# A change to a kernel

A Trainium2 kernel in Tile. Each change is traced through the code before it is run; then its result is given, and at the end why.

## The reference

~~~python
import jax, jax.numpy as jnp
from jax import lax
import numpy as np
D_MODEL = 1024
BATCH = 1
SEQ = 2048
DEPTH = 1
HEAD_DIM = 64
N_HEADS_FOX = D_MODEL // (2 * HEAD_DIM)
N_HEADS_SB = D_MODEL // (2 * HEAD_DIM)
D_FOX = N_HEADS_FOX * HEAD_DIM
D_SB = N_HEADS_SB * HEAD_DIM
D_MIX = D_FOX + D_SB
N_IN = 3 * D_FOX + 3 * D_SB + N_HEADS_FOX
BLOCK_Q = 128
D_FF = int(round(8 * D_MODEL / 3 / 64)) * 64
CONV_WIDTH = 3
N_MOD = 6
EPS = 1e-6
kernel_name = 'hybrid_fox_stickbreaking_convffn_adaln'
def rms_norm(x, g):
    xf = x.astype(jnp.float32)
    y = xf * lax.rsqrt(jnp.mean(xf * xf, axis=-1, keepdims=True) + EPS)
    return (y * g.astype(jnp.float32)).astype(x.dtype)
def split_heads(t, n_heads):
    B, S, _ = t.shape
    return t.reshape(B, S, n_heads, HEAD_DIM).transpose(0, 2, 1, 3)
def head_rms_norm(o, g):
    B, H, S, Dh = o.shape
    o = o.transpose(0, 2, 1, 3)
    return rms_norm(o, g.reshape(H, Dh)).reshape(B, S, H * Dh)
def to_blocks(t):
    B, H, S = t.shape[:3]
    nb = S // BLOCK_Q
    t = t.reshape((B, H, nb, BLOCK_Q) + t.shape[3:])
    return jnp.moveaxis(t, 2, 0)
def from_blocks(t):
    nb, B, H, bq, Dh = t.shape
    return jnp.moveaxis(t, 0, 2).reshape(B, H, nb * bq, Dh)
def forgetting_attention(q, k, v, log_f):
    S = q.shape[2]
    scale = HEAD_DIM ** -0.5
    F = jnp.cumsum(log_f.astype(jnp.float32), axis=-1)
    kpos = jnp.arange(S)
    nb = S // BLOCK_Q
    def one_block(args):
        i, q_blk, F_blk = args
        qpos = i * BLOCK_Q + jnp.arange(BLOCK_Q)
        s = jnp.einsum('bhqd,bhkd->bhqk', q_blk, k, preferred_element_type=jnp.float32) * scale
        s = s + F_blk[..., None] - F[:, :, None, :]
        causal = kpos[None, :] <= qpos[:, None]
        s = jnp.where(causal, s, -jnp.inf)
        p = jax.nn.softmax(s, axis=-1)
        return jnp.einsum('bhqk,bhkd->bhqd', p.astype(v.dtype), v)
    out = lax.map(one_block, (jnp.arange(nb), to_blocks(q), to_blocks(F)))
    return from_blocks(out)
def stick_breaking_attention(q, k, v):
    S = q.shape[2]
    scale = HEAD_DIM ** -0.5
    kpos = jnp.arange(S)
    nb = S // BLOCK_Q
    def one_block(args):
        i, q_blk = args
        qpos = i * BLOCK_Q + jnp.arange(BLOCK_Q)
        z = jnp.einsum('bhqd,bhkd->bhqk', q_blk, k, preferred_element_type=jnp.float32) * scale
        strict = kpos[None, :] < qpos[:, None]
        log_one_minus_beta = jnp.where(strict, jax.nn.log_sigmoid(-z), 0.0)
        rest = lax.cumsum(log_one_minus_beta, axis=3, reverse=True) - log_one_minus_beta
        log_a = jax.nn.log_sigmoid(z) + rest
        a = jnp.where(strict, jnp.exp(log_a), 0.0)
        return jnp.einsum('bhqk,bhkd->bhqd', a.astype(v.dtype), v)
    out = lax.map(one_block, (jnp.arange(nb), to_blocks(q)))
    return from_blocks(out)
def causal_depthwise_conv(u, w, b):
    C = u.shape[-1]
    y = lax.conv_general_dilated(
        u, w.astype(u.dtype).reshape(CONV_WIDTH, 1, C),
        window_strides=(1,), padding=[(CONV_WIDTH - 1, 0)],
        dimension_numbers=('NWC', 'WIO', 'NWC'), feature_group_count=C)
    return y + b.astype(u.dtype)
def setup_inputs(seed: int = 0) -> dict:
    key = jax.random.key(seed)
    ks = jax.random.split(key, 16)
    L, D = DEPTH, D_MODEL
    f32 = jnp.float32
    def nrm(k, shape, s):
        return jax.random.normal(k, shape, f32) * s
    return {
        'x': nrm(ks[0], (BATCH, SEQ, D), 1.0),
        'c': nrm(ks[1], (BATCH, D), 1.0),
        'w_ada': nrm(ks[2], (L, D, N_MOD * D), D ** -0.5),
        'b_ada': nrm(ks[3], (L, N_MOD * D), 0.02),
        'g_attn': 1.0 + nrm(ks[4], (L, D), 0.02),
        'w_in': nrm(ks[5], (L, D, N_IN), D ** -0.5),
        'b_fgate': 2.0 + nrm(ks[6], (L, N_HEADS_FOX), 0.5),
        'g_out_fox': 1.0 + nrm(ks[7], (L, D_FOX), 0.02),
        'g_out_sb': 1.0 + nrm(ks[8], (L, D_SB), 0.02),
        'w_out': nrm(ks[9], (L, D_MIX, D), D_MIX ** -0.5),
        'g_mlp': 1.0 + nrm(ks[10], (L, D), 0.02),
        'w_up': nrm(ks[11], (L, D, 2 * D_FF), D ** -0.5),
        'conv_w': nrm(ks[12], (L, CONV_WIDTH, 2 * D_FF), CONV_WIDTH ** -0.5),
        'conv_b': nrm(ks[13], (L, 2 * D_FF), 0.02),
        'w_down': nrm(ks[14], (L, D_FF, D), D_FF ** -0.5),
        'g_final': 1.0 + nrm(ks[15], (D,), 0.02),
    }
def reference(x, c, w_ada, b_ada, g_attn, w_in, b_fgate, g_out_fox, g_out_sb, w_out,
              g_mlp, w_up, conv_w, conv_b, w_down, g_final):
    sizes = [D_FOX, D_FOX, D_FOX, D_SB, D_SB, D_SB]
    offsets = np.cumsum(sizes).tolist()
    for l in range(DEPTH):
        mod = jax.nn.silu(c) @ w_ada[l] + b_ada[l]
        shift_a, scale_a, gate_a, shift_m, scale_m, gate_m = [
            m[:, None, :] for m in jnp.split(mod, N_MOD, axis=-1)]
        h = rms_norm(x, g_attn[l]) * (1.0 + scale_a) + shift_a
        proj = h @ w_in[l]
        q_f, k_f, v_f, q_s, k_s, v_s, f_logit = jnp.split(proj, offsets, axis=-1)
        log_f = jax.nn.log_sigmoid((f_logit + b_fgate[l]).astype(jnp.float32))
        o_fox = forgetting_attention(split_heads(q_f, N_HEADS_FOX), split_heads(k_f, N_HEADS_FOX),
                                     split_heads(v_f, N_HEADS_FOX), log_f.transpose(0, 2, 1))
        o_sb = stick_breaking_attention(split_heads(q_s, N_HEADS_SB), split_heads(k_s, N_HEADS_SB),
                                        split_heads(v_s, N_HEADS_SB))
        mix = jnp.concatenate([head_rms_norm(o_fox, g_out_fox[l]),
                               head_rms_norm(o_sb, g_out_sb[l])], axis=-1)
        x = x + gate_a * (mix @ w_out[l])
        h = rms_norm(x, g_mlp[l]) * (1.0 + scale_m) + shift_m
        u = causal_depthwise_conv(h @ w_up[l], conv_w[l], conv_b[l])
        u_gate, u_val = jnp.split(u, 2, axis=-1)
        x = x + gate_m * ((jax.nn.silu(u_gate) * u_val) @ w_down[l])
    return rms_norm(x, g_final)
_drawn_inputs = setup_inputs
def setup_inputs(seed=0):
    import zlib
    import numpy as np
    out = dict(_drawn_inputs(seed))
    spreads = {}
    factors = {'g_attn': 4.805,
     'g_out_fox': 7.924,
     'g_out_sb': 7.462,
     'g_mlp': 4.529,
     'conv_b': 5.551,
     'g_final': 2.85}
    for name, (base, spread) in spreads.items():
        noise = np.random.default_rng([zlib.crc32(name.encode()), seed]).standard_normal(out[name].shape)
        drawn = base * np.exp(spread * noise) if base else spread * noise
        out[name] = __import__('jax').numpy.asarray(drawn.astype(out[name].dtype))
    for name, factor in factors.items():
        out[name] = (out[name] * factor).astype(out[name].dtype)
    return out
~~~

## The kernel

This version passes the check below. Parts that the changes do not touch are left out, as marked.

~~~python
from contextlib import ExitStack
import concourse.bass as bass
import concourse.tile as tile
from concourse import mybir
from concourse._compat import with_exitstack
from concourse.masks import make_identity
F32 = mybir.dt.float32
F32R = mybir.dt.float32r
BF16 = mybir.dt.bfloat16
AF = mybir.ActivationFunctionType
ALU = mybir.AluOpType
PSUM = bass.MemoryType.PSUM
DRAM = bass.MemoryType.DRAM
P = 128
S = 2048
D = 1024
KT = D // P
HD = 64
NH = 8
NPAIR = 8
TB = 512
NTB = S // TB
DFF = 2752
NFULL = DFF // P
REST = DFF - NFULL * P
EPS = 1e-6
BIG = 1e30
@with_exitstack
def kernel_body(ctx: ExitStack, tc: tile.TileContext, x, c, w_ada, b_ada, g_attn, w_in, b_fgate,
                      g_out_fox, g_out_sb, w_out, g_mlp, w_up, conv_w, conv_b, w_down, g_final, out):
    nc = tc.nc
    x, out = x[0], out[0]
    w_ada, w_in, w_out, w_up, conv_w, w_down = w_ada[0], w_in[0], w_out[0], w_up[0], conv_w[0], w_down[0]
    def f(t):
        return t.bitcast(F32)
    def split(hi, lo, src, lo_engine=None):
        nc.scalar.activation(hi, src, AF.Copy)
        (lo_engine or nc.gpsimd).tensor_sub(lo, src, f(hi))
    const = ctx.enter_context(tc.tile_pool(name="const", bufs=1))
    dram = ctx.enter_context(tc.tile_pool(name="dram", bufs=1, space=DRAM))
    hs = [[dram.tile([P, 2, TB], F32, name=f"hs{t}_{k}") for k in range(KT)] for t in range(NTB)]
    os_ = [[dram.tile([P, TB], F32, name=f"os{p}_{t}") for t in range(NTB)] for p in range(NPAIR)]
    h2s = [dram.tile([P, 2, 2 * TB], F32, name=f"h2s{k}") for k in range(KT)]
    wos = [dram.tile([P, 2, D], F32, name=f"wos{k}") for k in range(KT)]
    x1s = [dram.tile([P, D], F32, name=f"x1s{t}") for t in range(S // P)]
    zs = [dram.tile([NH, TB], F32, name=f"zs{t}") for t in range(NTB)]
    fs = dram.tile([NH, S], F32, name="fs")
    rstd = [dram.tile([2 * NPAIR, TB], F32, name=f"rstd{t}") for t in range(NTB)]
    gate_m = dram.tile([P, D], F32, name="gate_m")
    ident = const.tile([P, P], F32, name="ident")
    make_identity(nc, ident)
    identb = const.tile([P, P], BF16, name="identb")
    make_identity(nc, identb)
    ones = const.tile([P, P], F32, name="ones")
    nc.vector.memset(ones, 1.0)
    masks = {}
    for kind, base in (("sb", -1), ("fox", 0)):
        m = masks[kind] = const.tile([P, P], BF16, name=f"mask_{kind}")
        nc.vector.memset(m, 0.0)
        nc.gpsimd.affine_select(out=m, in_=m, pattern=[[-1, P]], base=base, channel_multiplier=1,
                                compare_op=ALU.is_ge, fill=BIG)
    headsel = const.tile([P, 2], F32, name="headsel")
    nc.vector.memset(headsel, 0.0)
    nc.vector.memset(headsel[0:HD, 0:1], 1.0)
    nc.vector.memset(headsel[HD:P, 1:2], 1.0)
    var = [const.tile([P, 4, 2 * NPAIR], F32, name=f"var{t}") for t in range(NTB)]
    epsc = const.tile([P, 1], F32, name="epsc")
    nc.vector.memset(epsc, EPS)
    cols = const.tile([P, P], F32, name="cols")
    conv = const.tile([P, 4, 2 * NFULL + 1], F32, name="conv")
    cs = const.tile([P, KT], F32, name="cs")
    mod_a = const.tile([P, 2, KT], F32, name="mod_a")
    mod_m = const.tile([P, 2, KT], F32, name="mod_m")
    wf = [const.tile([P, KT, NH], F32R, name=f"wf{i}") for i in range(2)]
    bf_c = const.tile([NH, 1], F32, name="bf_c")
    R_C, R_GA, R_GM, R_GF, R_GS, R_BA = 0, 8, 16, 24, 28, 32
    def rms_scale(pool, xts, tag):
        n = len(xts)
        ss = pool.tile([P, n], F32, name=f"ss_{tag}", bufs=4)
        junk = pool.tile([P, D], BF16, name=f"junk_{tag}", bufs=1)
        for i, xt in enumerate(xts):
            nc.scalar.activation(junk, xt, AF.Square, accum_out=ss[:, i:i + 1])
        nc.scalar.activation(ss, ss, AF.Sqrt, bias=epsc, scale=1.0 / D)
        nc.vector.reciprocal(ss, ss)
        return ss
    def modulate(pool, pst, xts, mod, dest, done, tag, lo_engine=None, affine_dve=False):
        r = rms_scale(pool, xts, tag)
        n = len(xts) * P
        for i, xt in enumerate(xts):
            nc.vector.tensor_scalar_mul(xt, xt, r[:, i:i + 1])
        yield
        hs_ = []
        for kt in range(KT):
            ps = pst()
            for i, xt in enumerate(xts):
                nc.tensor.transpose(ps[:, i * P:(i + 1) * P], xt[:, kt * P:(kt + 1) * P], ident)
            hf = pool.tile([P, n], F32, name=f"hf_{tag}", bufs=2)
            if affine_dve:
                nc.vector.tensor_scalar(hf, ps[:, :n], mod[:, 0, kt:kt + 1], mod[:, 1, kt:kt + 1], ALU.mult, ALU.add)
            else:
                nc.scalar.activation(hf, ps[:, :n], AF.Identity, scale=mod[:, 0, kt:kt + 1], bias=mod[:, 1, kt:kt + 1])
            h = dest(kt)
            split(h[:, 0], h[:, 1], hf, lo_engine)
            hs_.append(h)
            if kt:
                done(kt - 1, hs_[kt - 1])
            yield
        done(KT - 1, hs_[-1])
        yield
    def drain(g):
        for _ in g:
            pass
    def interleave(main, n, fillers):
        live = [[g, k, 0] for g, k in fillers if g is not None]
        for i, _ in enumerate(main):
            tick()
            for e in live:
                while e[2] < (i + 1) * e[1] / n:
                    e[2] += 1
                    if next(e[0], StopIteration) is StopIteration:
                        e[2] = 1 << 30
        for e in live:
            while e[2] < e[1] and next(e[0], StopIteration) is not StopIteration:
                e[2] += 1
    pools = {}
    def open_pool(name, side=None, space=None):
        st = pools[name] = ExitStack()
        kw = dict(space=space) if space is not None else {}
        return st.enter_context(tc.tile_pool(name=name, bufs=1, side=side, reuse_waits="tile", **kw))
    def close_pool(*names):
        for name in names:
            pools.pop(name).close()
    psb = open_pool("psb", space=PSUM)
    psa = open_pool("psa", side="right", space=PSUM)
    sl_ = open_pool("sl")
    sb = open_pool("sb", side="right")
    px = open_pool("px", side="right")
    sm = open_pool("mod", side="right")
    def bank(pool, tag, bufs):
        return pool.tile([P, 512], F32, name=f"ps_{tag}", tag=tag, bufs=bufs)
    pj = lambda: bank(psa, "pj", 2)
    qk = lambda: bank(psb, "qk", 2)
    pt = lambda: bank(psb, "pt", 3)
    pv = lambda: bank(psb, "pv", 1)
    def load_x(tb):
        xts = [px.tile([P, D], F32, name="xt", tag="xt", bufs=4) for _ in range(TB // P)]
        for i, xt in enumerate(xts):
            nc.sync.dma_start(xt, x[tb * TB + i * P:tb * TB + (i + 1) * P, :])
        return xts
    def h_tile():
        return sl_.tile([P, 2, TB], F32R, name="hp", bufs=10)
    def wide():
        return f(h_tile()).rearrange("p a n -> p (a n)")
    NR = R_BA + 6 * KT
    rows = sm.tile([NR, P], F32, name="rows")
# ... lines 156 to 158 left out
    b = pv()
    nc.tensor.transpose(b[:, :NR], rows, ident[:NR, :NR])
    nc.vector.tensor_copy(cols[:, :NR], b[:, :NR])
    nc.scalar.activation(cs, cols[:, R_C:R_C + KT], AF.Silu)
    acc = [pj(), pj(), qk(), qk()]
    wsum0 = sm.tile([P, D], F32, name="wsum0")
    for kt in range(KT):
        w = [wide() if kt < 5 else sm.tile([P, D], F32, name="wa", bufs=6) for _ in range(2)]
        for i in range(2):
            nc.sync.dma_start(w[i], w_ada[kt * P:(kt + 1) * P, i * D:(i + 1) * D])
        for g in range(2):
            nc.tensor.matmul(acc[g][0:1, :], cs[:, kt:kt + 1], w[0][:, g * 512:(g + 1) * 512],
                             start=kt == 0, stop=kt == KT - 1)
        if kt == 0:
            nc.vector.tensor_scalar_mul(wsum0, w[1], cs[:, 0:1])
        else:
            nc.vector.scalar_tensor_tensor(wsum0, w[1], cs[:, kt:kt + 1], wsum0, ALU.mult, ALU.add)
    for g in range(2):
        nc.tensor.matmul(acc[2 + g][0:1, :], ones[:, 0:1], wsum0[:, g * 512:(g + 1) * 512], start=True, stop=True)
    xt0 = load_x(0)
    row = sm.tile([1, 2 * D], F32, name="row")
    for g in range(4):
        if g % 2:
            nc.vector.tensor_copy(row[:, g * 512:(g + 1) * 512], acc[g][0:1, :])
        else:
            nc.scalar.activation(row[:, g * 512:(g + 1) * 512], acc[g][0:1, :], AF.Copy)
    row16 = sm.tile([2 * KT, P], F32, name="row16")
    nc.sync.dma_start(row16, row)
    b = pv()
    nc.tensor.transpose(b[:, :2 * KT], row16, ident[:2 * KT, :2 * KT])
    nc.vector.tensor_add(mod_a[:, 1], b[:, 0:KT], cols[:, R_BA:R_BA + KT])
    nc.vector.tensor_add(mod_a[:, 0], b[:, KT:2 * KT], cols[:, R_BA + KT:R_BA + 2 * KT])
    nc.vector.scalar_tensor_tensor(mod_a[:, 0], mod_a[:, 0], 1.0, cols[:, R_GA:R_GA + KT], ALU.add, ALU.mult)
    wfr = sm.tile([P, KT, NH], F32, name="wfr")
    nc.sync.dma_start(wfr, w_in[:, 6 * 512:6 * 512 + NH].rearrange("(k p) n -> p k n", p=P))
    split(wf[0], wf[1], wfr)
    nc.sync.dma_start(bf_c, b_fgate.rearrange("o n -> n o"))
    close_pool("mod")
    sx = open_pool("sx", side="right")
    def forget_sums():
        carry = 0.0
        for t in range(NTB):
            z = px.tile([NH, TB], F32, name="fz", tag="hf_a", bufs=2)
            e = px.tile([NH, TB], F32, name="fe", tag="z", bufs=2)
            nc.sync.dma_start(z, zs[t])
            nc.scalar.activation(e, z, AF.Abs)
            nc.scalar.activation(e, e, AF.Exp, scale=-1.0)
            nc.scalar.activation(e, e, AF.Ln, bias=1.0)
            nc.vector.scalar_tensor_tensor(e, z, 0.0, e, ALU.min, ALU.subtract)
            nc.vector.tensor_tensor_scan(z, e, e, carry, ALU.add, ALU.bypass)
            carry = px.tile([NH, 1], F32, name="carry", bufs=2)
            nc.vector.tensor_copy(carry, z[:, TB - 1:TB])
            nc.sync.dma_start(fs[:, t * TB:(t + 1) * TB], z)
    def load_w(kind, p):
        base = (0 if kind == "fox" else 3 * 512) + p * P
        tiles = []
        for kt in range(KT):
            raw = sl_.tile([P, 3, P], F32, name="wraw", bufs=2)
            nc.sync.dma_start(raw, w_in[kt * P:(kt + 1) * P, base:base + 1024 + P].rearrange(
                "p (a n) -> p a n", n=P)[:, 0:9:4, :])
            w = sl_.tile([P, 2, 3, P], F32R, name="w", bufs=8)
            split(w[:, 0], w[:, 1], raw, nc.vector if kind == "sb" else None)
            tiles.append(w)
        return tiles
    def accumulate(acc, n, w, h, kt):
        for i, (a, bb) in enumerate(((0, 0), (0, 1), (1, 0))):
            nc.tensor.matmul(acc, w[kt][:, a, n], h[:, bb], start=kt == 0 and i == 0, stop=kt == KT - 1 and i == 2)
    def finish_proj(aq, ak, w, hts, res):
        Q = sb.tile([P, 2, 2, TB], F32R, name="Q", bufs=2)
        K = sb.tile([P, 2, TB], F32R, name="K", bufs=5)
        V = sb.tile([P, 4, 2, P], F32R, name="V", bufs=5)
        q2 = sl_.tile([P, 2, TB], F32R, name="q2", bufs=2)
        k2 = sl_.tile([P, 2, TB], F32R, name="q2", bufs=2)
        nc.scalar.activation(q2[:, 0], aq, AF.Copy, scale=-HD ** -0.5)
        nc.vector.scalar_tensor_tensor(q2[:, 1], aq, -HD ** -0.5, f(q2[:, 0]), ALU.mult, ALU.subtract)
        for h in range(2):
            for r in range(2):
                nc.sync.dma_start(f(Q[r * HD:(r + 1) * HD, h]), f(q2[h * HD:(h + 1) * HD]))
        split(k2[:, 0], k2[:, 1], ak, nc.vector)
        for h in range(2):
            for r in range(2):
                nc.sync.dma_start(f(K[r * HD:(r + 1) * HD, h]), f(k2[h * HD:(h + 1) * HD, r]))
        yield
        av = pj()
        for kt in range(KT):
            accumulate(av, 2, w, hts[kt], kt)
            if kt % 2:
                yield
        vT = sl_.tile([P, TB], F32, name="vT", tag="f512", bufs=2)
        nc.scalar.activation(vT, av, AF.Copy)
        b = pt()
        for t in range(4):
            nc.tensor.transpose(b[:, t * P:(t + 1) * P], vT[:, t * P:(t + 1) * P], ident)
        bv = b.rearrange("p (t h d) -> p t h d", t=4, h=2)
        split(V[:, :, :, 0:HD], V[:, :, :, HD:P], bv, nc.vector)
        res.append((Q, K, V))
        yield
    def proj(tb, w, res):
        hts = []
        aq, ak = pj(), pj()
        for kt in range(KT):
            h = h_tile()
            nc.sync.dma_start(f(h), hs[tb][kt])
            hts.append(h)
            accumulate(aq, 0, w, h, kt)
            accumulate(ak, 1, w, h, kt)
            yield
        yield from finish_proj(aq, ak, w, hts, res)
    def norm_proj(tb, xts, w, res):
        aq, ak = pj(), pj()
        z = px.tile([NH, TB], F32, name="z", bufs=2)
        hts = []
        def done(kt, h):
            hts.append(h)
            nc.sync.dma_start(hs[tb][kt], f(h))
            b = pt()
            for i, (a, bb) in enumerate(((0, 0), (0, 1), (1, 0))):
                nc.tensor.matmul(b[0:NH], wf[a][:, kt], h[:, bb], start=i == 0, stop=i == 2)
            if kt == 0:
                nc.vector.tensor_scalar_add(z, b[0:NH], bf_c)
            else:
                nc.vector.tensor_add(z, b[0:NH], z)
            accumulate(aq, 0, w, h, kt)
            accumulate(ak, 1, w, h, kt)
        yield from modulate(px, pt, xts, mod_a, lambda kt: h_tile(), done, "a", nc.vector if tb == 0 else None, tb > 0)
        nc.sync.dma_start(zs[tb], z)
        yield from finish_proj(aq, ak, w, hts, res)
        if tb == NTB - 1:
            forget_sums()
    def logits(kind, cw, need, qcols, hl, Q, K, last):
        b = qk()
        nc.tensor.matmul(b[:, :cw], Q[:, hl, 0, qcols], K[:, hl, :cw], start=True, stop=False)
        nc.tensor.matmul(b[:, :cw], Q[:, hl, 1, qcols], K[:, hl, :cw], start=False, stop=not last)
        if last:
            nc.tensor.matmul(b[:, need - P:need], identb, masks[kind], start=False, stop=True)
        return b
    def weighted(o, kts, blk, V, hl, first, last, diag, dve_hi=False):
        b = pt()
        at = sb.tile([P, 2, 2 * 2 * P], F32R, name="at", bufs=3)
        order = [(1, 0), (0, 0), (0, 1), (1, 1)]
        for i, (kk, qi) in enumerate(order):
            if not (diag and i == 0):
                nc.tensor.transpose(b[:, i * P:(i + 1) * P], blk(kts[kk], qi), ident)
# ... lines 302 to 309 left out
        for kk, kt in enumerate(kts):
            for w in range(2):
                rhs = at[:, w].rearrange("p (s q) -> p s q", q=P)[:, 0:4:3, :] if kk else at[:, w, P:3 * P]
                nc.tensor.matmul(o[:, 0:2 * P], V[kt // 4][:, kt % 4, hl, :], rhs,
                                 start=first and kk == 0 and w == 0, stop=last and kk == 1 and w == 1)
    def sb_head(j, qc, hl, Q, K, V, o):
        n = (2 * j + 2 + 3) // 4
        right = [None, None]
        for ch in range(n - 1, -1, -1):
            at = []
            for qi in range(2):
                need = min(512, (2 * j + qi + 1) * P - ch * 512)
                b = logits("sb", max(need, 2 * P), need, slice((qc + qi) * P, (qc + qi + 1) * P), hl, Q, K[ch],
                           ch == n - 1)
                r = sx.tile([P, 512 + 1], F32, name="r", bufs=8)
                a = sx.tile([P, 512], F32, name="a", bufs=8)
                nc.scalar.activation(r[:, :need], b[:, :need], AF.Sigmoid)
                nc.scalar.activation(a[:, :need], b[:, :need], AF.Sigmoid, scale=-1.0)
                if right[qi] is None:
                    nc.gpsimd.memset(r[:, need:need + 1], 1.0)
                else:
                    nc.gpsimd.tensor_copy(r[:, need:need + 1], right[qi][:, 0:1])
                rev = r[:, 0:need + 1][:, ::-1]
                nc.vector.tensor_tensor_scan(rev, rev, rev, 1.0, ALU.mult, ALU.bypass)
                (nc.vector if (ch + qi) % 3 == 0 else nc.gpsimd).tensor_mul(a[:, :need], a[:, :need], r[:, 1:need + 1])
                right[qi] = r
                at.append(a)
            yield
            nk = min(4, 2 * j + 2 - 4 * ch)
            for m in range(0, nk, 2):
# ... lines 340 to 343 left out
    def fox_head(j, qc, hl, Q, K, V, o, Fb, ls):
        n = (2 * j + 2 + 3) // 4
        rows_ = []
        for qi in range(2):
            W = (2 * j + qi + 1) * P
            a = sx.tile([P, S], F32, name="p", bufs=4)
            mn = None
            for ch in range(n):
# ... lines 352 to 355 left out
                m2 = sx.tile([P, 1], F32, name="mn", bufs=8)
# ... lines 357 to 368 left out
    def tick(n=1):
        for d in deferred:
            d[1] -= n
        while deferred and deferred[0][1] <= 0:
            deferred.pop(0)[0]()
    def attend(kind, p, tb, res, Fbs):
        Q = res[tb][0]
        K = [r[1] for r in res]
        V = [r[2] for r in res]
        oT = sb.tile([P, TB], F32, name="oT", bufs=2)
        if kind == "fox":
            ls = sx.tile([P, 2, 4], F32, name="ls", bufs=2)
        mp = p if kind == "fox" else p + 4
        def head_var(j2):
            sq = sx.tile([P, 2 * P], F32, name="sq", bufs=2)
            cols_ = slice(j2 * 2 * P, (j2 + 1) * 2 * P)
            nc.gpsimd.tensor_mul(sq, oT[:, cols_], oT[:, cols_])
            def reduce():
                b = pt()
                for t in range(2):
                    nc.tensor.matmul(b[:, 2 * t:2 * t + 2], sq[:, t * P:(t + 1) * P], headsel, start=True, stop=True)
                v = var[tb][:, 2 * j2:2 * j2 + 2, 2 * mp:2 * mp + 2]
                bv = b[:, 0:4].rearrange("p (t h) -> p t h", t=2)
                if kind == "fox":
                    l = ls[:, :, 2 * j2:2 * j2 + 2]
                    nc.vector.scalar_tensor_tensor(l, l, EPS, l, ALU.mult, ALU.mult)
                    nc.vector.scalar_tensor_tensor(v, bv, 1.0 / HD, l.rearrange("p h t -> p t h"), ALU.mult, ALU.add)
                else:
                    nc.vector.tensor_scalar(v, bv, 1.0 / HD, EPS, ALU.mult, ALU.add)
            deferred.append([reduce, 10])
        for j2 in range(2):
            j = 2 * tb + j2
            for hl in range(2):
                o = pv()
                if kind == "sb":
                    yield from sb_head(j, 2 * j2, hl, Q, K, V, o)
                else:
                    yield from fox_head(j, 2 * j2, hl, Q, K, V, o, Fbs[hl], ls)
                o2 = sb.tile([HD, 2 * P], F32, name="o2", bufs=2)
                nc.scalar.activation(o2, o[HD:P, 0:2 * P], AF.Copy)
                nc.vector.tensor_add(oT[hl * HD:(hl + 1) * HD, j2 * 2 * P:(j2 + 1) * 2 * P], o[0:HD, 0:2 * P], o2)
            head_var(j2)
        nc.sync.dma_start(os_[mp][tb], oT)
        yield
    def fold_out(gt):
        for kt in range(KT):
            raw = wide()
            nc.sync.dma_start(raw, w_out[kt * P:(kt + 1) * P, :])
            nc.vector.scalar_tensor_tensor(raw, raw, cols[:, R_GF + kt:R_GF + kt + 1], gt, ALU.mult, ALU.mult)
            for n in range(2):
                w = h_tile()
                split(w[:, 0], w[:, 1], raw[:, n * TB:(n + 1) * TB])
                nc.sync.dma_start(wos[kt][:, :, n * TB:(n + 1) * TB], f(w))
                yield
    def late_mod():
# ... lines 424 to 433 left out
        for k in range(4):
            nc.tensor.transpose(b[:, k * P:k * P + 2 * NFULL + 1], cr[:, k], ident[:2 * NFULL + 1, :2 * NFULL + 1])
        nc.vector.tensor_copy(conv, b.rearrange("p (k n) -> p k n", k=4)[:, :, 0:2 * NFULL + 1])
        yield
        late = ((2, 0), (5, 1), (3, None), (4, None))
        for part, gate in late:
            wsum = wide()
            for kt in range(KT):
                w = wide()
                nc.sync.dma_start(w, w_ada[kt * P:(kt + 1) * P, part * D:(part + 1) * D])
                if kt == 0:
                    nc.gpsimd.tensor_scalar_mul(wsum, w, cs[:, 0:1])
                else:
                    nc.gpsimd.tensor_scalar_mul(w, w, cs[:, kt:kt + 1])
                    nc.gpsimd.tensor_add(wsum, wsum, w)
                yield
            if gate is not None:
                gt = wide()
                nc.sync.dma_start(gt, b_ada[0:1, part * D:(part + 1) * D].to_broadcast([P, D]))
                for n in range(2):
                    b = pt()
                    nc.tensor.matmul(b, ones, wsum[:, n * 512:(n + 1) * 512], start=True, stop=True)
                    nc.vector.tensor_add(gt[:, n * 512:(n + 1) * 512], b, gt[:, n * 512:(n + 1) * 512])
                    yield
                if gate == 0:
                    yield from fold_out(gt)
                else:
                    nc.sync.dma_start(gate_m, gt)
            else:
# ... lines 463 to 466 left out
                nc.vector.tensor_add(mod_m[:, i], cb[:, 0:KT], cols[:, R_BA + part * KT:R_BA + (part + 1) * KT])
                yield
        nc.vector.scalar_tensor_tensor(mod_m[:, 0], mod_m[:, 0], 1.0, cols[:, R_GM:R_GM + KT], ALU.add, ALU.mult)
        yield
    units = [(k, p, tb) for k in ("sb", "fox") for p in range(4) for tb in range(NTB)]
    weights = {}
    results = {}
    def proj_gen(u, xts=None):
        kind, p, tb = u
        if tb == 0:
            weights[kind, p] = load_w(kind, p)
            results[kind, p] = []
        if (kind, p) == ("sb", 0):
            return norm_proj(tb, xts or load_x(tb), weights[kind, p], results[kind, p])
        return proj(tb, weights[kind, p], results[kind, p])
    HT = 2 * P
    def head_scale(tb, b, pool):
        v = var[tb].rearrange("p t h -> p (t h)")
        nc.scalar.activation(v, v, AF.Sqrt)
        nc.vector.reciprocal(v, v)
        nc.tensor.transpose(b[0:8 * NPAIR, 0:P], v, ident)
        r = pool.tile([8 * NPAIR, P], F32, name="rs", bufs=1)
        nc.vector.tensor_copy(r, b[0:8 * NPAIR, 0:P])
        for t in range(4):
            nc.sync.dma_start(rstd[tb][:, t * P:(t + 1) * P], r[2 * NPAIR * t:2 * NPAIR * (t + 1)])
    def load_o(u, p):
        o = p2a.tile([P, HT], F32, name="o", bufs=4)
        nc.sync.dma_start(o, os_[p][u // 2][:, (u % 2) * HT:(u % 2 + 1) * HT])
        return o
    def make_mix(u, mix, pool, loaded=()):
        for p in range(NPAIR):
            o = loaded.pop(0) if loaded else load_o(u, p)
            r = p2a.tile([P, HT], F32, name="r", bufs=4)
            for h in range(2):
                nc.sync.dma_start(r[h * HD:(h + 1) * HD],
                                  rstd[u // 2][2 * p + h:2 * p + h + 1,
                                               (u % 2) * HT:(u % 2 + 1) * HT].to_broadcast([HD, HT]))
            nc.gpsimd.tensor_mul(o, o, r)
            m = pool.tile([P, 2, HT], F32R, name="mix", bufs=8)
            split(m[:, 0], m[:, 1], o, nc.vector)
            mix.append(m)
            yield
    def out_proj(u, mix, x1_tile, acc_bank, xts):
        for t in range(2):
            row = u * HT + t * P
            xt = x1_tile()
            nc.sync.dma_start(xt, x[row:row + P, :])
# ... lines 514 to 526 left out
    def first_mix(loaded):
        mix = mix0
        for kt, _ in enumerate(make_mix(0, mix, p2a, loaded)):
            w = p2a.tile([P, 2, D], F32R, name=f"wo{kt}")
            nc.sync.dma_start(f(w), wos[kt])
            wo.append(w)
            yield
    def first_out():
        pair = sx.tile([P, S], F32, name="p", bufs=4)
        halves = [pair[:, :D], pair[:, D:]]
        yield from out_proj(0, mix0, lambda: halves.pop(0), lambda: bank(psc, "bc", 2), [])
    drain(proj_gen(units[0], xt0))
    lm = late_mod()
    Fbs = None
    tail = None
    for i, u in enumerate(units):
        kind, p, tb = u
        nxt = units[i + 1] if i + 1 < len(units) else None
# ... lines 545 to 548 left out
        if kind == "fox" and tb == 0:
            Fbs = [[sx.tile([P, TB], F32, name="Fb", bufs=9) for _ in range(NTB)] for _ in range(2)]
            for t in range(NTB):
                for h in range(2):
                    nc.sync.dma_start(Fbs[h][t],
                                      fs[2 * p + h:2 * p + h + 1, t * TB:(t + 1) * TB].to_broadcast([P, TB]))
        if kind == "fox":
            n = sum(2 * (2 + 2 * tb + j2 + 1) for j2 in range(2)) + 1
        else:
            n = sum(2 * (tb + 1 + 2 * tb + j2 + 1) for j2 in range(2)) + 1
        if i >= len(units) - 2:
            head_scale(i - len(units) + 2, pt(), sx)
        if nxt is None:
            drain(lm)
            close_pool("sl", "psa")
            psc = open_pool("psc", side="right", space=PSUM)
            p2a = open_pool("p2a")
            loaded = [load_o(0, p) for p in range(4)]
            wo = []
            tail = first_mix(loaded)
        interleave(attend(kind, p, tb, results[kind, p], Fbs), n,
                   [(nxt and proj_gen(nxt), KT + (9 if u[:2] == ("sb", 0) else 6)), (lm if kind == "fox" else None, 4), (tail, 12)])
    drain(first_out())
    tick(1 << 20)
    for t in range(2, NTB):
        head_scale(t, bank(psc, "bc", 2), p2a)
    close_pool("fx", "sb", "psb")
    psd = open_pool("psd", space=PSUM)
    hp_ = open_pool("hp2", side="right")
    wp = open_pool("wup", side="right")
    p2b = open_pool("p2b")
    def h2_tiles():
        return [hp_.tile([P, 2, 2 * TB], F32R, name="h2", bufs=8) for _ in range(KT)]
    h2 = h2_tiles()
    def finish_out(u, xts):
        sl = slice(u % 4 * HT, (u % 4 + 1) * HT)
        def dest(kt):
            if u < 4:
                return h2[kt][:, :, sl]
            return p2b.tile([P, 2, HT], F32R, name="h_m", bufs=2)
        def done(kt, h):
            if u >= 4:
                nc.sync.dma_start(h2s[kt][:, :, sl], f(h))
        return modulate(p2b, lambda: bank(psd, "t", 2), xts, mod_m, dest, done, "m")
    NU = S // HT
    def x1_tile():
        return p2b.tile([P, D], F32, name="x1", bufs=4)
# ... lines 596 to 600 left out
        xts = []
# ... lines 602 to 609 left out
    with ExitStack() as c3:
        sb = c3.enter_context(tc.tile_pool(name="sb3", bufs=1, reuse_waits="tile"))
        gf = sb.tile([P, D], F32, name="gf")
        nc.sync.dma_start(gf, g_final.rearrange("(o n) -> o n", o=1).to_broadcast([P, D]))
        gm = sb.tile([P, D], F32, name="gm")
        nc.sync.dma_start(gm, gate_m)
        halo = sb.tile([P, 2 * NFULL + 1, 2], F32, name="halo")
        nc.vector.memset(halo, 0.0)
        def load_up(col_sets):
            raw = wp.tile([P, KT, P], F32, name="wuraw", bufs=2)
            at = 0
            for col, n in col_sets:
                nc.sync.dma_start(raw[:, :, at:at + n], w_up[:, col:col + n].rearrange("(k p) n -> p k n", p=P))
                at += n
            w = wp.tile([P, 2, KT, P], F32R, name="wu", bufs=2)
            split(w[:, 0], w[:, 1], raw)
            return w
        def up(w, h2, tb, idx):
# ... lines 628 to 632 left out
            y = sb.tile([P, TB + 2], F32, name="y", bufs=3)
            u = sb.tile([P, TB], F32, name="u", bufs=4)
# ... lines 635 to 641 left out
        def load_down(ci):
            n = P if ci < NFULL else REST
            raw = sb.tile([P, D], F32, name="wdraw", bufs=1)
            for r in range(P // n):
                nc.sync.dma_start(raw[r * n:(r + 1) * n], w_down[ci * P:ci * P + n, :])
            nc.gpsimd.tensor_mul(raw, raw, gm)
            w = sb.tile([P, 2, D], F32R, name="wd", bufs=3)
            split(w[:, 0], w[:, 1], raw)
            return w
        def up_tile(ci, h2):
            g = sb.tile([P, 2, 2 * TB], F32R, name="g", bufs=4)
# ... lines 653 to 662 left out
            else:
                wg = load_up([(ci * P, REST), (DFF + ci * P, REST)])
                for tb in range(2):
                    sl = slice(tb * TB, (tb + 1) * TB)
                    ug = up(wg, h2, tb, 2 * NFULL)
                    sg = sb.tile([P, TB], F32, name="u", bufs=4)
                    nc.scalar.activation(sg[REST:P], ug[0:REST], AF.Silu)
                    nc.vector.tensor_mul(sg[REST:P], sg[REST:P], ug[REST:P])
                    gh = sb.tile([P, TB], F32R, name="gh", bufs=1)
# ... lines 672 to 674 left out
            return g
        def down(parts, acc, tail):
            for t in range(8):
                for n in range(2):
# ... lines 679 to 689 left out
        def finish(accs, row):
            r = rms_scale(sb, accs, "f")
            for i, a in enumerate(accs):
                nc.vector.scalar_tensor_tensor(a, a, r[:, i:i + 1], gf, ALU.mult, ALU.mult)
                nc.sync.dma_start(out[(row + i) * P:(row + i + 1) * P, :], a)
# ... lines 695 to 697 left out
        for job in jobs + [None]:
# ... lines 699 to 707 left out
            if pending is not None:
                (ps_, pc), pg = pending
                if pc == 0:
                    for t in range(8):
                        a = sb.tile([P, D], F32, name="acc", bufs=9)
# ... lines 713 to 722 left out
_INS = ['x', 'c', 'w_ada', 'b_ada', 'g_attn', 'w_in', 'b_fgate', 'g_out_fox', 'g_out_sb', 'w_out', 'g_mlp', 'w_up',
        'conv_w', 'conv_b', 'w_down', 'g_final']
def kernel(**inputs):
# ... lines 726 to 732 left out
    for name in _INS:
        a = _np.ascontiguousarray(inputs[name])
        arrays[f"in_{name}_dram"] = a
        args.append(nc.dram_tensor(f"in_{name}_dram", a.shape, _mybir.dt.from_np(a.dtype), kind="ExternalInput").ap())
    args.append(nc.dram_tensor("out_dram", (1, S, D), F32, kind="ExternalOutput").ap())
# ... lines 738 to 742 left out
~~~

## The check

Each version is built for the chip and then run in the instruction-level simulator with its race detector on. The run must end, and the outputs must be finite and agree with the reference within bounds. A version can fail by a data race, a semaphore race, a deadlock, NaN or inf, wrong values, a read of memory that it has not written, or a refusal by the build. The simulator fills memory that was never written with NaN and refuses most reads of bytes that still belong to an earlier tile. Tile gives a tile its slot at its first write; tiles of one tag take their slots in the order in which the code first writes them, while other ready work may be reordered; a deadlock over slots is found when the kernel is built.

## Change 1, to the kernel above

~~~diff
--- before.py
+++ after.py
@@ -43,6 +43,8 @@
     h2s = [dram.tile([P, 2, 2 * TB], F32, name=f"h2s{k}") for k in range(KT)]
     wos = [dram.tile([P, 2, D], F32, name=f"wos{k}") for k in range(KT)]
     x1s = [dram.tile([P, D], F32, name=f"x1s{t}") for t in range(S // P)]
+    vs = {k: [[dram.tile([P, 4, 2, P], F32, name=f"vs_{k}{p}_{t}") for t in range(NTB)] for p in range(2)]
+          for k in ("sb", "fox")}
     zs = [dram.tile([NH, TB], F32, name=f"zs{t}") for t in range(NTB)]
     fs = dram.tile([NH, S], F32, name="fs")
     rstd = [dram.tile([2 * NPAIR, TB], F32, name=f"rstd{t}") for t in range(NTB)]
@@ -71,20 +73,22 @@
     cs = const.tile([P, KT], F32, name="cs")
     mod_a = const.tile([P, 2, KT], F32, name="mod_a")
     mod_m = const.tile([P, 2, KT], F32, name="mod_m")
-    wf = [const.tile([P, KT, NH], F32R, name=f"wf{i}") for i in range(2)]
+    LO = 32
+    wf = const.tile([P, KT, LO + NH], F32R, name="wf")
     bf_c = const.tile([NH, 1], F32, name="bf_c")
     R_C, R_GA, R_GM, R_GF, R_GS, R_BA = 0, 8, 16, 24, 28, 32
-    def rms_scale(pool, xts, tag):
+    def rms_scale(pool, xts, tag, junk=None):
         n = len(xts)
         ss = pool.tile([P, n], F32, name=f"ss_{tag}", bufs=4)
-        junk = pool.tile([P, D], BF16, name=f"junk_{tag}", bufs=1)
+        if junk is None:
+            junk = pool.tile([P, D], BF16, name=f"junk_{tag}", bufs=1)
         for i, xt in enumerate(xts):
             nc.scalar.activation(junk, xt, AF.Square, accum_out=ss[:, i:i + 1])
         nc.scalar.activation(ss, ss, AF.Sqrt, bias=epsc, scale=1.0 / D)
         nc.vector.reciprocal(ss, ss)
         return ss
-    def modulate(pool, pst, xts, mod, dest, done, tag, lo_engine=None, affine_dve=False):
-        r = rms_scale(pool, xts, tag)
+    def modulate(pool, pst, xts, mod, dest, done, tag, lo_engine=None, affine_dve=False, junk=None):
+        r = rms_scale(pool, xts, tag, junk)
         n = len(xts) * P
         for i, xt in enumerate(xts):
             nc.vector.tensor_scalar_mul(xt, xt, r[:, i:i + 1])
@@ -163,7 +167,13 @@
     acc = [pj(), pj(), qk(), qk()]
     wsum0 = sm.tile([P, D], F32, name="wsum0")
     for kt in range(KT):
-        w = [wide() if kt < 5 else sm.tile([P, D], F32, name="wa", bufs=6) for _ in range(2)]
+        if kt < 5:
+            w = [wide(), wide()]
+        elif kt < KT - 1:
+            w = f(sb.tile([P, 2, 2, TB], F32R, name="Q", bufs=2)).rearrange("p h a n -> p h (a n)")
+            w = [w[:, 0], w[:, 1]]
+        else:
+            w = [f(sb.tile([P, 2, TB], F32R, name="K", bufs=5)).rearrange("p a n -> p (a n)") for _ in range(2)]
         for i in range(2):
             nc.sync.dma_start(w[i], w_ada[kt * P:(kt + 1) * P, i * D:(i + 1) * D])
         for g in range(2):
@@ -191,7 +201,8 @@
     nc.vector.scalar_tensor_tensor(mod_a[:, 0], mod_a[:, 0], 1.0, cols[:, R_GA:R_GA + KT], ALU.add, ALU.mult)
     wfr = sm.tile([P, KT, NH], F32, name="wfr")
     nc.sync.dma_start(wfr, w_in[:, 6 * 512:6 * 512 + NH].rearrange("(k p) n -> p k n", p=P))
-    split(wf[0], wf[1], wfr)
+    nc.gpsimd.memset(f(wf), 0.0)
+    split(wf[:, :, 0:NH], wf[:, :, LO:LO + NH], wfr)
     nc.sync.dma_start(bf_c, b_fgate.rearrange("o n -> n o"))
     close_pool("mod")
     sx = open_pool("sx", side="right")
@@ -211,22 +222,25 @@
             nc.sync.dma_start(fs[:, t * TB:(t + 1) * TB], z)
     def load_w(kind, p):
         base = (0 if kind == "fox" else 3 * 512) + p * P
+        n = 2 if p % 2 else 4
         tiles = []
         for kt in range(KT):
-            raw = sl_.tile([P, 3, P], F32, name="wraw", bufs=2)
-            nc.sync.dma_start(raw, w_in[kt * P:(kt + 1) * P, base:base + 1024 + P].rearrange(
-                "p (a n) -> p a n", n=P)[:, 0:9:4, :])
-            w = sl_.tile([P, 2, 3, P], F32R, name="w", bufs=8)
-            split(w[:, 0], w[:, 1], raw, nc.vector if kind == "sb" else None)
+            rows_ = w_in[kt * P:(kt + 1) * P]
+            raw = sl_.tile([P, 4, P], F32, name="wraw", bufs=2)
+            nc.sync.dma_start(raw[:, 0:2], rows_[:, base:base + 5 * P].rearrange("p (a n) -> p a n", n=P)[:, 0:5:4, :])
+            if n == 4:
+                nc.sync.dma_start(raw[:, 2:4], rows_[:, base + 1024:base + 1024 + 2 * P].rearrange("p (a n) -> p a n", n=P))
+            w = sl_.tile([P, 2, 4, P], F32R, name="w", bufs=8)
+            split(w[:, 0, 0:n], w[:, 1, 0:n], raw[:, 0:n], nc.vector if kind == "sb" or p < 1 else None)
             tiles.append(w)
         return tiles
     def accumulate(acc, n, w, h, kt):
         for i, (a, bb) in enumerate(((0, 0), (0, 1), (1, 0))):
             nc.tensor.matmul(acc, w[kt][:, a, n], h[:, bb], start=kt == 0 and i == 0, stop=kt == KT - 1 and i == 2)
-    def finish_proj(aq, ak, w, hts, res):
+    def finish_proj(kind, p, tb, aq, w, hts, res):
         Q = sb.tile([P, 2, 2, TB], F32R, name="Q", bufs=2)
         K = sb.tile([P, 2, TB], F32R, name="K", bufs=5)
-        V = sb.tile([P, 4, 2, P], F32R, name="V", bufs=5)
+        V = sb.tile([P, 4, 2, P], F32R, name="V", bufs=6)
         q2 = sl_.tile([P, 2, TB], F32R, name="q2", bufs=2)
         k2 = sl_.tile([P, 2, TB], F32R, name="q2", bufs=2)
         nc.scalar.activation(q2[:, 0], aq, AF.Copy, scale=-HD ** -0.5)
@@ -234,55 +248,71 @@
         for h in range(2):
             for r in range(2):
                 nc.sync.dma_start(f(Q[r * HD:(r + 1) * HD, h]), f(q2[h * HD:(h + 1) * HD]))
+        ak = pj()
+        for kt in range(KT):
+            accumulate(ak, 1, w, hts[kt], kt)
+            if kt % 2:
+                yield
         split(k2[:, 0], k2[:, 1], ak, nc.vector)
         for h in range(2):
             for r in range(2):
                 nc.sync.dma_start(f(K[r * HD:(r + 1) * HD, h]), f(k2[h * HD:(h + 1) * HD, r]))
         yield
-        av = pj()
-        for kt in range(KT):
-            accumulate(av, 2, w, hts[kt], kt)
-            if kt % 2:
-                yield
-        vT = sl_.tile([P, TB], F32, name="vT", tag="f512", bufs=2)
-        nc.scalar.activation(vT, av, AF.Copy)
-        b = pt()
-        for t in range(4):
-            nc.tensor.transpose(b[:, t * P:(t + 1) * P], vT[:, t * P:(t + 1) * P], ident)
-        bv = b.rearrange("p (t h d) -> p t h d", t=4, h=2)
-        split(V[:, :, :, 0:HD], V[:, :, :, HD:P], bv, nc.vector)
+        spill = vs[kind][p // 2][tb]
+        if p % 2:
+            nc.sync.dma_start(f(V), spill)
+        else:
+            V1 = sb.tile([P, 4, 2, P], F32R, name="V", bufs=6)
+            for i in range(2):
+                av = pj()
+                for t in range(2):
+                    tok = slice((2 * i + t) * P, (2 * i + t + 1) * P)
+                    for kt in range(KT):
+                        for m, (a, bb) in enumerate(((0, 0), (0, 1), (1, 0))):
+                            nc.tensor.matmul(av[:, t * 2 * P:(t + 1) * 2 * P], hts[kt][:, a, tok], w[kt][:, bb, 2:4],
+                                             start=kt == 0 and m == 0, stop=kt == KT - 1 and m == 2)
+                        if kt % 4 == 3:
+                            yield
+                av = av.rearrange("p (t e h d) -> p t e h d", t=2, e=2, h=2)
+                for e, v in enumerate((V, V1)):
+                    v = v[:, 2 * i:2 * i + 2]
+                    split(v[:, :, :, 0:HD], v[:, :, :, HD:P], av[:, :, e], nc.vector)
+            nc.sync.dma_start(spill, f(V1))
         res.append((Q, K, V))
         yield
-    def proj(tb, w, res):
+    def proj(kind, p, tb, w, res):
         hts = []
-        aq, ak = pj(), pj()
+        aq = pj()
         for kt in range(KT):
             h = h_tile()
             nc.sync.dma_start(f(h), hs[tb][kt])
             hts.append(h)
             accumulate(aq, 0, w, h, kt)
-            accumulate(ak, 1, w, h, kt)
-            yield
-        yield from finish_proj(aq, ak, w, hts, res)
+            if kt % 2:
+                yield
+        yield from finish_proj(kind, p, tb, aq, w, hts, res)
     def norm_proj(tb, xts, w, res):
-        aq, ak = pj(), pj()
-        z = px.tile([NH, TB], F32, name="z", bufs=2)
+        aq = pj()
+        z = px.tile([LO + NH, TB], F32, name="z", bufs=2)
         hts = []
         def done(kt, h):
             hts.append(h)
             nc.sync.dma_start(hs[tb][kt], f(h))
             b = pt()
-            for i, (a, bb) in enumerate(((0, 0), (0, 1), (1, 0))):
-                nc.tensor.matmul(b[0:NH], wf[a][:, kt], h[:, bb], start=i == 0, stop=i == 2)
+            for i in range(2):
+                nc.tensor.matmul(b[0:LO + NH], wf[:, kt], h[:, i], start=i == 0, stop=i == 1)
             if kt == 0:
-                nc.vector.tensor_scalar_add(z, b[0:NH], bf_c)
+                nc.vector.tensor_copy(z, b[0:LO + NH])
             else:
-                nc.vector.tensor_add(z, b[0:NH], z)
+                nc.vector.tensor_add(z, b[0:LO + NH], z)
             accumulate(aq, 0, w, h, kt)
-            accumulate(ak, 1, w, h, kt)
-        yield from modulate(px, pt, xts, mod_a, lambda kt: h_tile(), done, "a", nc.vector if tb == 0 else None, tb > 0)
-        nc.sync.dma_start(zs[tb], z)
-        yield from finish_proj(aq, ak, w, hts, res)
+        yield from modulate(px, pt, xts, mod_a, lambda kt: h_tile(), done, "a", nc.vector if tb == 0 else None, tb > 0,
+                            f(sb.tile([P, 2, 2 * 2 * P], F32R, name="at", bufs=3)).rearrange("p a n -> p (a n)"))
+        zl = px.tile([NH, TB], F32, name="zl", tag="hf_a", bufs=2)
+        nc.vector.tensor_copy(zl, z[LO:LO + NH])
+        nc.vector.scalar_tensor_tensor(zl, z[0:NH], bf_c, zl, ALU.add, ALU.add)
+        nc.sync.dma_start(zs[tb], zl)
+        yield from finish_proj("sb", 0, tb, aq, w, hts, res)
         if tb == NTB - 1:
             forget_sums()
     def logits(kind, cw, need, qcols, hl, Q, K, last):
@@ -321,8 +351,8 @@
                 need = min(512, (2 * j + qi + 1) * P - ch * 512)
                 b = logits("sb", max(need, 2 * P), need, slice((qc + qi) * P, (qc + qi + 1) * P), hl, Q, K[ch],
                            ch == n - 1)
-                r = sx.tile([P, 512 + 1], F32, name="r", bufs=8)
-                a = sx.tile([P, 512], F32, name="a", bufs=8)
+                r = sx.tile([P, 512 + 1], F32, name="r", bufs=7)
+                a = sx.tile([P, 512], F32, name="a", bufs=7)
                 nc.scalar.activation(r[:, :need], b[:, :need], AF.Sigmoid)
                 nc.scalar.activation(a[:, :need], b[:, :need], AF.Sigmoid, scale=-1.0)
                 if right[qi] is None:
@@ -444,7 +474,10 @@
                 if kt == 0:
                     nc.gpsimd.tensor_scalar_mul(wsum, w, cs[:, 0:1])
                 else:
-                    nc.gpsimd.tensor_scalar_mul(w, w, cs[:, kt:kt + 1])
+                    if 0:
+                        nc.scalar.activation(w, w, AF.Copy, scale=cs[:, kt:kt + 1])
+                    else:
+                        nc.gpsimd.tensor_scalar_mul(w, w, cs[:, kt:kt + 1])
                     nc.gpsimd.tensor_add(wsum, wsum, w)
                 yield
             if gate is not None:
@@ -478,7 +511,7 @@
             results[kind, p] = []
         if (kind, p) == ("sb", 0):
             return norm_proj(tb, xts or load_x(tb), weights[kind, p], results[kind, p])
-        return proj(tb, weights[kind, p], results[kind, p])
+        return proj(kind, p, tb, weights[kind, p], results[kind, p])
     HT = 2 * P
     def head_scale(tb, b, pool):
         v = var[tb].rearrange("p t h -> p (t h)")
@@ -490,13 +523,13 @@
         for t in range(4):
             nc.sync.dma_start(rstd[tb][:, t * P:(t + 1) * P], r[2 * NPAIR * t:2 * NPAIR * (t + 1)])
     def load_o(u, p):
-        o = p2a.tile([P, HT], F32, name="o", bufs=4)
+        o = p2a.tile([P, HT], F32, name="o", bufs=3)
         nc.sync.dma_start(o, os_[p][u // 2][:, (u % 2) * HT:(u % 2 + 1) * HT])
         return o
     def make_mix(u, mix, pool, loaded=()):
         for p in range(NPAIR):
             o = loaded.pop(0) if loaded else load_o(u, p)
-            r = p2a.tile([P, HT], F32, name="r", bufs=4)
+            r = p2a.tile([P, HT], F32, name="r", bufs=3)
             for h in range(2):
                 nc.sync.dma_start(r[h * HD:(h + 1) * HD],
                                   rstd[u // 2][2 * p + h:2 * p + h + 1,
@@ -563,11 +596,11 @@
             close_pool("sl", "psa")
             psc = open_pool("psc", side="right", space=PSUM)
             p2a = open_pool("p2a")
-            loaded = [load_o(0, p) for p in range(4)]
+            loaded = [load_o(0, p) for p in range(3)]
             wo = []
             tail = first_mix(loaded)
         interleave(attend(kind, p, tb, results[kind, p], Fbs), n,
-                   [(nxt and proj_gen(nxt), KT + (9 if u[:2] == ("sb", 0) else 6)), (lm if kind == "fox" else None, 4), (tail, 12)])
+                   [(nxt and proj_gen(nxt), nxt and (KT + 16 if nxt[:2] == ("sb", 0) else KT + 2 if nxt[1] % 2 else KT + 10)), (lm if kind == "fox" and 4 * p + tb >= 1 else None, 5), (tail, 12)])
     drain(first_out())
     tick(1 << 20)
     for t in range(2, NTB):
~~~

### Trace

**Step 1. The hunks in order.**
- `vs`: 16 DRAM tiles `[P, 4, 2, P]`, keyed by kind, `p // 2` and tb.
- `wf`: one F32R tile `[P, KT, 40]`, with lo weights at columns 32:40.
- `rms_scale` and `modulate`: optional `junk`.
- Ada loop: kt 5 to 7 borrow the `Q` and `K` tags of `sb`.
- `wf` gets a memset, then two column splits.
- `load_w`: four slots, with V of pairs p and p+1 loaded on even p.
- `finish_proj`: K after Q, V token-major, `V` bufs=6, spill or reload.
- `proj` and `norm_proj`: aq only; z has 40 rows; new `zl`; junk from tag `at`.
- `sb_head`: `r` and `a` from 8 bufs to 7.
- `late_mod`: a dead `if 0`.
- `p2a`: `o` and `r` from 4 bufs to 3, with three preloads.
- `interleave`: new filler counts, and `lm` starts one unit later at 5 steps.

**Step 2. Gate weights.** Does the packed stationary read unwritten columns? `nc.gpsimd.memset(f(wf), 0.0)` covers all 40 columns before the splits fill 0:8 and 32:40. The matmul writes `b[0:40]`, one bank, 512 columns. Rows 0:8 hold hi·(h0+h1) and rows 32:40 hold lo·(h0+h1). Their sum adds only the tiny lo·lo term. `tensor_copy(zl, z[LO:LO + NH])` reads from partition 32, a quadrant start. The next instruction has two SBUF tensors, `z[0:NH]` and `zl`, both starting in quadrant 0, so the two-quadrant hazard that the Trainium skill describes under "VectorE: DVE Perf Modes" is absent. Tile orders the two through `zl`.

**Step 3. Junk and ada loads.** `at` is `[P, 2, 512]` F32R, viewed as `[P, 1024]`; it fits a Square of `[P, D]`. kt 5 and 6 take one `Q` tile each (bufs=2), and kt 7 takes two `K` tiles of five. kt 0 to 4 take ten `wide()` tiles of ten. Each view is `[P, 1024]`, filled by its DMA before the matmul or VectorE read. Nothing is short.

**Step 4. Weight columns.** `rows_[:, base:base+5P]` with `0:5:4` gives groups 0 and 4, offsets base and base+512: q and k. Offsets base+1024 and base+1152 are V of p and p+1. At p=2 fox the end is 256+1280=1536, inside the V section. On odd p, n=2, and only slots 0 and 1 are read by `accumulate`. Slots 2:4 are unwritten there, but `w[kt][:, bb, 2:4]` is read only in the even branch.

**Step 5. V in PSUM.** Could the second token group damage the first? For i=0, t=0 fills columns 0:256 through kt=7, then t=1 starts at 256:512. The skill's PSUM page says `first_mm` clears bits over the bank and not data. Group t=0 is finished, so its sums stay. `av[:, :, e]` is `[P, 2, 2, 64]`, equal to `v[:, :, :, 0:HD]` with two blocks. The subtract has one PSUM input.

**Step 6. V slots and spill.** At attend (sb,1,3) four V tiles are live, and the next even projection adds V and V1: six of six. While attending (sb,0,3), four live, the odd projection adds one, and a V1 ends with its spill DMA. Slots come from a free pool, so a long-lived V does not block rotation. `vs[kind][p // 2][tb]` is written on even p by `nc.sync.dma_start(spill, f(V1))` and read on the following odd p. Same name, same shape, tracked tile.

**Step 7. The `hp` tag.** hts now hold eight of ten slots until the last V matmul. `fold_out` may hold gt, raw and w, making eleven wanted. A waiting w needs an hts release, which depends on projection matmuls and not on `late_mod`; other ready work may go ahead. `late_mod` is partly left out, so its unseen tiles cannot be counted.

**Step 8. Filler counts: does each generator reach its end?** `interleave` calls `next` at most k times, since its closing loop stops at `e[2] < e[1]`.
- Odd `proj`: 4 yields, then ak 4, after K 1, after `res.append` 1: 10. `KT + 2` is 10.
- Even `proj`: 4+4+1+8+1=18, where 8 is 2 i × 2 t × 2 (kt 3, 7). `KT + 10` is 18.
- `norm_proj`: `modulate` yields once after scaling, 8 times over kt, once after the last `done`: 10. `finish_proj` yields 4+1+8+1=14. Total 24. `KT + 16` is 24.

For the first two, the last yield follows `res.append`, and nothing remains. For `norm_proj` the tail remains: `if tb == NTB - 1: forget_sums()`. It runs only on the 25th `next`. The earlier count had 10+1+4+1=16 yields against `KT + 9` = 17, so one call was left for it.

**Step 9. Can a 25th call arise?** It would need `(i + 1) * e[1] / n` to exceed 24, thus more main steps than n. The generator for (sb,0,3) is made while (sb,0,2) is attended. n there is 2·(3+5)+2·(3+6)+1=35. `sb_head` at j=4 has three chunks and five m trips; at j=5 three and six. With the visible yield per chunk and one per m trip, that makes 8 and 9 per head, twice each, plus the closing yield: 35. The m body is left out, but its count fits n exactly. At i=34 the bound is 35·24/35=24.0, and `e[2]` stops at 24. The generator is created inside that call, so nothing else can drain it; it is dropped at its final yield. The unit drained outright, `units[0]`, has tb=0 and skips the tail.

**Step 10. Who then writes `fs`?** The only visible writer is `nc.sync.dma_start(fs[:, t * TB:(t + 1) * TB], z)` inside `forget_sums`. At (fox,0,0) the loads read `fs[2 * p + h:2 * p + h + 1, ...]` into every `Fb` tile. Those DRAM bytes were never written. `zs` is filled but never consumed.

**Step 11. The rest.** `sb_head` with 7 bufs holds at most the current two, the previous two and a few being retired; no cycle is shown. `loaded` asks for three `o` tiles with bufs=3, and each is consumed before the fourth `load_o`. The space total cannot be formed from the printed lines. The dead branch in `late_mod` changes nothing.

**Step 12. Weighing.** The certain fault is the missing call of `forget_sums`: `fs` is read unwritten on every schedule. The first symptom is expected to be that read of never-written memory, with NaN through the fox logits as the alternative name for the same event. Slot pressure on `hp` ranks below it as merely possible.

Verdict before the run: it reads memory that it has not written, or goes out of bounds (chance of passing: 4 in 100).

### Result

The version produced NaN or inf.

~~~text
NonfiniteError: fs_176 has 65536 nan elements, 100%
~~~

## Trying a fix

Steps 8 to 10 found it: `KT + 16` allows 24 `next` calls, but `forget_sums` needs the 25th. `fs` is `[8, 2048]` in F32 and never written, matching the message's 100%. The repair can supply that call; the cap is where it was lost.

~~~diff
--- before.py
+++ after.py
@@ -601,5 +601,5 @@
             tail = first_mix(loaded)
         interleave(attend(kind, p, tb, results[kind, p], Fbs), n,
-                   [(nxt and proj_gen(nxt), nxt and (KT + 16 if nxt[:2] == ("sb", 0) else KT + 2 if nxt[1] % 2 else KT + 10)), (lm if kind == "fox" and 4 * p + tb >= 1 else None, 5), (tail, 12)])
+                   [(nxt and proj_gen(nxt), nxt and (KT + 17 if nxt[:2] == ("sb", 0) else KT + 2 if nxt[1] % 2 else KT + 10)), (lm if kind == "fox" and 4 * p + tb >= 1 else None, 5), (tail, 12)])
     drain(first_out())
     tick(1 << 20)
~~~

With 25 calls the generator of (sb,0,3) passes its last yield, and `forget_sums` writes all four column blocks of `fs` before the fox units load them. Its tiles share the tags `hf_a` and `z`, whose earlier users are finished by then, so no slot cycle is expected. The other (sb,0) units merely end one call later. Wrong fox values or a race hidden by the NaN remain possible, but a pass is likely. Chance of passing: 89 in 100.

The patched version passed the check.

The run confirms that one more call lets `forget_sums` fill `fs`, and that the tags `hf_a` and `z` hold its tiles without a slot cycle; the patched version was not run on a chip. The patch cures the fault and gives up no part of the change. The budget is still a count kept by hand, now 25 for 24 yields. The odd and even `proj` counts need no mend, as nothing follows their last yield.

## Why change 1 failed

The rule comes from the code: text after a generator's last `yield` runs only if `next` is called once more. With no more than `n` main steps, both loops in `interleave` stop at the budget, so a budget equal to the number of yields drops that text without an error. Before the change, 16 yields met `KT + 9` = 17, which left one call for the tail.

A chip would be harmed too, though it was not run: `fs` would hold leftover DRAM bytes, so the forget terms in fox attention would be meaningless.

The trace in hindsight. The forecast was right about the failure and its cause, but its verdict named a read of unwritten memory where the result is NaN or inf. Steps 8 and 10 decided it, and the counts in steps 8 and 9 hold. The message reports NaN in `fs` itself; step 12 expected a report of the read of never-written memory as the first symptom and gave NaN, through the fox logits, only as the alternative.

Step 9's count of main steps rested partly on left-out lines of `sb_head`; the wholly NaN `fs` agrees with it. Step 7 left slot pressure on `hp` open because `late_mod` is partly left out. A reported value means that the build finished, so no slot deadlock was found there. The patched version keeps the same ten `hp` slots, and passes.

To carry over. When a change alters how often a generator yields and also the number of `next` calls budgeted for it, recount both and check that one call remains for any code after the last `yield`.
